# A change to a kernel

A Trainium2 kernel in raw Bass. Each change is traced through the code before it is run; then its result is given, and at the end why.

## The inputs

From the reference program:

~~~python
D_MODEL = 1024
BATCH = 1
SEQ = 256
DEPTH = 2
N_MIXERS = 3
N_HEADS = 8
HEAD_DIM = D_MODEL // N_HEADS
ROT_DIM = HEAD_DIM // 4
ROPE_THETA = 500000.0
MOBA_BLOCK = 256
MOBA_TOPK = 3
Q_CHUNK = 16
POOL_WINDOWS = (2, 4, 8, 16)
N_POOL_GROUPS = len(POOL_WINDOWS)
POOL_GROUP_DIM = D_MODEL // N_POOL_GROUPS
CONV_WIDTH = 3
D_FF = 4 * D_MODEL
NORM_EPS = 1e-6
NEG_INF = -1e30
CHUNK = 64
N_A_LAYERS = DEPTH // 2
N_B_LAYERS = DEPTH - N_A_LAYERS
MLA_HEADS = 8
Q_LORA = 384
KV_LORA = 256
NOPE_DIM = 128
ROPE_DIM = 64
V_DIM = 128
ROPE_THETA_2 = 10000.0
Q_BLOCK = 128
B_HEADS = 16
B_HEAD_DIM = 64
LEFT_CHUNKS = 8
BAND = (LEFT_CHUNKS + 1) * CHUNK
MAX_REL = 256
REL_TABLE = MAX_REL + CHUNK
D_FF_2 = -(-8 * D_MODEL // (3 * 256)) * 256
EPS = 1e-6
_drawn_inputs = setup_inputs
def setup_inputs(seed=0):
    out = dict(first_inputs(seed))
    for name, value in second_inputs(seed + 1).items():
        if name != "x":
            out[name + "_2"] = value
    return out
def setup_inputs(seed=0):
    import zlib
    import numpy as np
    out = dict(_drawn_inputs(seed))
    spreads = {}
    factors = {'norm_mix': 4.478, 'mla_g_q_2': 4.225, 'b_rel_table_2': 3.767}
    for name, (base, spread) in spreads.items():
        noise = np.random.default_rng([zlib.crc32(name.encode()), seed]).standard_normal(out[name].shape)
        drawn = base * np.exp(spread * noise) if base else spread * noise
        out[name] = __import__('jax').numpy.asarray(drawn.astype(out[name].dtype))
    for name, factor in factors.items():
        out[name] = (out[name] * factor).astype(out[name].dtype)
    return out
~~~

## The kernel

This version passes the check below. Parts that the changes do not touch are left out, as marked.

~~~python
from contextlib import ExitStack
import concourse.bass as bass
from concourse import mybir
F32 = mybir.dt.float32
F32R = mybir.dt.float32r
I32 = mybir.dt.int32
ALU = mybir.AluOpType
ACT = mybir.ActivationFunctionType
P = 128
T = 256
TT = T // P
D = 1024
KT = D // P
DFF1 = 4 * D
DFF2 = 2816
W = 2048
SLOTS = 4
HALF = 512
FC = 256
EPS = 1e-6
# ... lines 21 to 29 left out
H1, HD1, ROT1 = 8, 128, 16
QL, KVL, ROT2 = 384, 256, 32
REL = 320
C_IDENT = 0
# ... lines 34 to 36 left out
C_BAND = C_CHUNKED + T
C_ONES = C_BAND + 4 * 3 * P
NCONST = C_ONES + P
CHUNKS = []
def plan():
    def add(kind, n, width=W):
        first = len(CHUNKS)
# ... lines 44 to 46 left out
        first = len(CHUNKS)
# ... lines 48 to 54 left out
        first = len(CHUNKS)
# ... lines 56 to 61 left out
    at = {}
# ... lines 63 to 79 left out
AT = plan()
# ... lines 81 to 103 left out
NORMS = ["mix0", "mlp0", "mix1", "mlp1", "final", "pre0", "lora", "post0", "fpre0", "fpost0",
         "kvsrc", "post1", "fpre1", "fpost1"]
NORM = {name: i for i, name in enumerate(NORMS)}
def two_blocks(nc, a, out):
    with ExitStack() as ctx:
        def sb(name, shape, dt=F32):
            return ctx.enter_context(nc.sbuf_tensor(name, shape, dt))
        def sem(name):
            return ctx.enter_context(nc.semaphore(name))
# ... lines 113 to 116 left out
        xs = sb("xs", [P, TT, D])
        junk = sb("junk", [P, D])
        act_hi = sb("act_hi", [P, KT, T], F32R)
        act_lo = sb("act_lo", [P, KT, T], F32R)
        rows = sb("rows", [P, ROW_SLOTS, D])
        const = sb("const", [P, NCONST])
        arena = sb("arena", [P, 8192])
# ... lines 124 to 129 left out
        NA = ROT1 + ROT2
        ang = sb("ang", [P, TT, NA])
        turns = sb("turns", [P, TT, NA])
        red = sb("red", [P, TT, NA])
        red2 = sb("red2", [P, TT, NA])
        cos = sb("cos", [P, TT, NA])
# ... lines 136 to 148 stand in the diff
        relu = arena[:, 0:512]
        hf = arena[:, 512:1024]
        gate = arena[:, 1024:1536]
        bias = arena[:, 0:2048].rearrange("p (a n) -> p a n", a=8)
        probs = sb("probs", [P, 3, 3 * P])
        probsT = sb("probsT", [P, 2, 3 * P])
        V = xs
        V2 = arena[:, 2048:4096].rearrange("p (t n) -> p t n", t=TT)
        ident = const[:, C_IDENT:C_IDENT + P]
# ... lines 158 to 160 left out
        ps = ctx.enter_context(nc.psum_tensor("ps", [P, 8 * HALF], F32))
        def bank(b, lo=0, hi=HALF):
            return ps[:, b * HALF + lo:b * HALF + hi]
# ... lines 164 to 166 left out
        w_used = sem("w_used")
        row_loaded = [sem(f"row_loaded{s}") for s in range(ROW_SLOTS)]
        first_row_loaded = sem("first_row_loaded")
        row_used = sem("row_used")
# ... lines 171 to 182 left out
        x_ready = sem("x_ready")
        squares = sem("squares")
        var_ready = sem("var_ready")
        root_ready = sem("root_ready")
        xs_ready = sem("xs_ready")
        turned = sem("turned")
        act_hi_ready = sem("act_hi_ready")
        act_lo_ready = sem("act_lo_ready")
        acc_part = sem("acc_part")
        pool_part = sem("pool_part")
        scale_ready = sem("scale_ready")
# ... lines 194 to 196 left out
        qkv_v = sem("qkv_copied_dve")
        roped = sem("roped")
        heads_turned = sem("heads_turned")
# ... lines 200 to 211 stand in the diff
        kn_copied = sem("kn_copied")
        v_copied = sem("v_copied")
        kT_copied = sem("kT_copied")
        vs_copied = sem("vs_copied")
        qT_copied = sem("qT_copied")
        class Ffn:
            def __init__(self, name, first):
                self.first = first
                self.scaled = sem(name + "_scaled")
                self.act_done = sem(name + "_act_done")
                self.h_done = sem(name + "_h_done")
                self.hi_done = sem(name + "_hi_done")
                self.lo_done = sem(name + "_lo_done")
# ... lines 225 to 230 stand in the diff
                self.normed = sem(name + "_normed")
                self.p_turned = sem(name + "_p_turned")
                self.p_copied = sem(name + "_p_copied")
                self.mixed = sem(name + "_mixed")
                self.o_hi = sem(name + "_o_hi")
                self.o_lo = sem(name + "_o_lo")
        mlp = [Ffn("mlp0", AT["mlp0"]), Ffn("mlp1", AT["mlp1"])]
        ffn = [Ffn("ffn0", AT["ffn0"]), Ffn("ffn1", AT["ffn1"])]
# ... lines 239 to 244 stand in the diff
                "pre1": 7, "fpre1": 8}
        XSR = {"mix0": 0, "mlp0": 1, "mix1": 2, "mlp1": 3, "pre0": 4, "lora": 5, "fpre0": 6,
               "kvsrc": 7, "pre1": 8, "fpre1": 9}
        ACTN = {"mix0": 0, "mlp0": 1, "mix1": 2, "mlp1": 3, "pre0": 4, "lora": 5, "fpre0": 6,
                "kvsrc": 7, "pre1": 8, "fpre1": 9}
        ACC = {"wo": 0, "mlp0": 1, "mlp1": 2, "mwo": 3, "ffn0": 4, "bwo": 5, "ffn1": 6}
# ... lines 251 to 257 stand in the diff
            return h, t, slice(h * HALF, (h + 1) * HALF)
        def act_quarter(acts, name, p):
            h, t, _ = quarter(name, p)
            return acts[:, 4 * h:4 * h + 4, t * P:(t + 1) * P]
# ... lines 262 to 267 stand in the diff
        w_down1 = a["mlp_w_down"].rearrange("l (n k p) f -> l n p k f", p=P, k=2)
        w_gate2 = a["ffn_w_gate_2"].rearrange("l (k p) (n f) -> l n p k f", p=P, f=FC)
        w_up2 = a["ffn_w_up_2"].rearrange("l (k p) (n f) -> l n p k f", p=P, f=FC)
# ... lines 271 to 315 left out
        def row(name, lo=0, hi=D):
            return rows[:, ROW[name] % ROW_SLOTS, lo:hi]
        def wait_row(eng, name):
            if name == "mix0":
                eng.wait_ge(first_row_loaded, 16)
            else:
                eng.wait_ge(row_loaded[ROW[name] % ROW_SLOTS], ROW_LANDED[name])
# ... lines 323 to 397 left out
        BOTH = "both token tiles"
        def norm_stat(name, t, what, lo=0, hi=1):
            n = 2 * NORM[name]
            return stat[:, what, n:n + 2, 0] if t is BOTH else stat[:, what, n + t, lo:hi]
        def squares_after(name, t):
            n = 2 * NORM[name] + t + 1
            if NORM[name] > NORM["lora"]:
                n += 2
            elif name == "lora":
                n += t + 1
            return n
# ... lines 409 to 467 left out
        def _(act):
# ... lines 469 to 479 left out
            def hi_before(c):
                while cursor[0] < NCH and PREV[cursor[0]] < c:
                    hi_next()
# ... lines 483 to 486 left out
            def sum_squares(name, t, src, width, col=0):
                nc.scalar.activation(junk[:, col * HALF:col * HALF + width], src, ACT.Square,
                                     accum_out=norm_stat(name, t, 0, col, col + 1)).then_inc(squares, 1)
            def root(name, t, width=1):
                count = 2 if t is BOTH else 1
                act.wait_ge(var_ready, 2 * NORM[name] + (2 if t is BOTH else t + 1))
                nc.scalar.activation(norm_stat(name, t, 2, 0, width), norm_stat(name, t, 1, 0, width),
                                     ACT.Sqrt).then_inc(root_ready, count)
            def stats(name):
                for t in range(TT):
                    act.wait_ge(x_ready, x_done(name, t))
                    if t:
                        act.wait_ge(squares, squares_after(name, 0))
                    sum_squares(name, t, x[:, t, :], D)
                root(name, BOTH)
            def copy_turned(name):
                for p in range(4):
                    act.wait_ge(turned, 4 * TURN[name] + p + 1)
                    nc.scalar.activation(act_quarter(act_hi, name, p), bank(4 + p).rearrange("p (k t) -> p k t", t=P),
                                         ACT.Copy).then_inc(act_hi_ready, 1)
            def attention(at, w_o):
                pairs = at.heads == 16
                for h in range(at.heads + 3):
# ... lines 510 to 515 left out
                    if 0 <= g < at.heads and (not pairs or g % 2):
                        act.wait_ge(at.mixed, g + 1)
                        k = g // 2 if pairs else g
                        nc.scalar.activation(act_hi[:, k, :], bank(7, 0, T), ACT.Copy).then_inc(at.o_hi, 1)
                    if h < at.heads:
                        act.wait_ge(at.maxed, h + 1)
                        for t in range(TT):
# ... lines 523 to 529 stand in the diff
                        preload(ACT.Sqrt)
                    if due(cursor[0], w_o, h, at.heads):
                        hi_next()
            def mlp_layer(f, layer):
                n0 = f.first
                def head(i, first):
                    act.wait_ge(w_used, n0 + 1 if first else i * 2 + n0)
# ... lines 537 to 539 left out
                def tail(i, first, last=False):
                    act.wait_ge(f.h_done, i + 1)
                    if not first and not last:
                        act.wait_ge(w_used, i * 2 + (n0 + 1))
# ... lines 544 to 619 left out
            for b in range(4):
                act.wait_ge(pooled, b + 1)
                nc.scalar.activation(act_hi[:, 2 * b:2 * b + 2, :].rearrange("p k t -> p (k t)"), bank(4 + b),
                                     ACT.Copy).then_inc(act_hi_ready, 1)
            hi_before(AT["pool"])
            copy_turned("mlp1")
# ... lines 626 to 674 stand in the diff
            copy_turned("fpre0")
            stats("fpre0")
            preload(ACT.Silu)
            ffn_layer(ffn[0])
            hi_before(ffn[0].first + 32)
# ... lines 680 to 683 left out
            act.wait_ge(diagonal_ready, 2 * SPREAD["kvsrc"] + 2)
            for n in range(2):
                c = AT["kvv"] + 2 * n
                hi_before(c + 1)
                act.wait_ge(w_used, c + 2)
                nc.scalar.activation(V2[:, 0, n * HALF:(n + 1) * HALF], bank(2 * n), ACT.Copy,
                                     scale=norm_stat("kvsrc", 0, 6)).then_inc(vs_copied, 1)
# ... lines 691 to 701 left out
        def _(dve):
            cursor = [0]
            links = [0]
            def link(ins):
                links[0] += 1
                ins.then_inc(chain, 1)
                dve.wait_ge(chain, links[0])
# ... lines 709 to 712 left out
            def lo_before(c):
                while cursor[0] < NCH and PREV[cursor[0]] < c:
                    lo_next()
# ... lines 716 to 719 left out
            def mean_square(name, t, widths=(D,), before=None):
                dve.wait_ge(squares, squares_after(name, 1 if t is BOTH else t))
                for i, w in enumerate(widths):
                    ins = nc.vector.tensor_scalar(norm_stat(name, t, 1, i, i + 1), norm_stat(name, t, 0, i, i + 1),
                                                  norm_stat(before, t, 4) if before else 1.0 / w, EPS,
                                                  ALU.mult, ALU.add)
                ins.then_inc(var_ready, 2 if t is BOTH else 1)
# ... lines 727 to 742 left out
            def scaled(dst, src, name, t, gain, col=0):
                return nc.vector.scalar_tensor_tensor(out=dst, in0=src, scalar=norm_stat(name, t, 6, col, col + 1),
                                                      in1=gain, op0=ALU.mult, op1=ALU.mult)
            def norm(name):
                inverse_root(name, BOTH)
                wait_row(dve, name)
                for p in range(4):
                    h, t, cols = quarter(name, p)
# ... lines 751 to 764 left out
            def late_roots(name, square=False):
                inverse_root(name, BOTH)
                if square:
                    link(nc.vector.tensor_tensor(norm_stat(name, BOTH, 4), norm_stat(name, BOTH, 6),
                                                 norm_stat(name, BOTH, 6), ALU.mult))
                else:
                    dve.sem_inc(scale_ready, 2)
            def gained(name, p):
# ... lines 773 to 784 stand in the diff
                for p in range(4):
                    dve.wait_ge(act_hi_ready, 4 * ACTN[name] + p + 1)
                    nc.vector.tensor_tensor(act_quarter(act_lo, name, p), bank(4 + p).rearrange("p (k t) -> p k t", t=P),
                                            act_quarter(act_hi, name, p).bitcast(F32), ALU.subtract)\
                        .then_inc(act_lo_ready, 1)
            def residual(done, acc, scales=None, then=None):
                for p in range(4):
                    h, t, cols = quarter(then, p)
                    dve.wait_ge(*((acc_part, 3 * acc + p + 1) if p < 3 else (w_used, done)))
                    part = bank(2 * t + h)
                    if scales:
                        ins = nc.vector.scalar_tensor_tensor(out=x[:, t, cols], in0=part,
                                                             scalar=norm_stat(scales, t, 4),
                                                             in1=x[:, t, cols], op0=ALU.mult, op1=ALU.add)
                    else:
                        ins = nc.vector.tensor_tensor(x[:, t, cols], x[:, t, cols], part, ALU.add)
                    ins.then_inc(x_ready, 1)
                    if then:
                        gained(then, p)
            def post(name, before=None, then=None):
                wait_row(dve, name)
                for t in range(TT):
# ... lines 807 to 809 left out
                    for h in range(2):
                        cols = slice(h * HALF, (h + 1) * HALF)
# ... lines 812 to 817 left out
            def rope(src, dst, c, s, n, tmp):
                x1, x2 = src
                y1, y2 = dst
                nc.vector.tensor_tensor(tmp[0], x1, c, ALU.mult)
                nc.vector.tensor_tensor(tmp[1], x2, s, ALU.mult)
                nc.vector.tensor_tensor(tmp[2], x2, c, ALU.mult)
                link(nc.vector.tensor_tensor(tmp[3], x1, s, ALU.mult))
                nc.vector.tensor_tensor(y1, tmp[0], tmp[1], ALU.subtract)
                return nc.vector.tensor_tensor(y2, tmp[2], tmp[3], ALU.add)
            def attention(at, masks, w_o):
                pairs = at.heads == 16
                for h in range(at.heads + 4):
                    if h < at.heads:
# ... lines 831 to 833 left out
                        for t in range(TT):
                            lo, hi = (0, P) if t == 0 else (P, 3 * P)
                            ins = nc.vector.tensor_tensor_reduce(
# ... lines 837 to 844 stand in the diff
                        c = at.col + 2 * g
                        link(nc.vector.reciprocal(soft[:, 3, c:c + 2], soft[:, 2, c:c + 2]))
                        for t in range(TT):
                            lo, hi = (0, P) if t == 0 else (P, 3 * P)
                            ins = nc.vector.tensor_scalar(probs[:, g % 3, lo:hi], probs[:, g % 3, lo:hi],
# ... lines 850 to 852 left out
                    if 0 <= g < at.heads and (not pairs or g % 2):
                        k = g // 2 if pairs else g
                        dve.wait_ge(at.o_hi, k + 1)
                        nc.vector.tensor_tensor(act_lo[:, k, :], bank(7, 0, T), act_hi[:, k, :].bitcast(F32),
                                                ALU.subtract).then_inc(at.o_lo, 1)
                    if h and due(cursor[0], w_o, h - 1, at.heads):
                        lo_next()
            def hidden_lo(f, i, last=False):
                hi, lo = (last_hhi, last_hlo) if last else (hhi, hlo)
                dve.wait_ge(f.hi_done, i + 1)
# ... lines 863 to 869 stand in the diff
                    if not first:
                        dve.wait_ge(f.lo_done, i)
                    nc.vector.tensor_tensor(hf, relu, relu, ALU.mult).then_inc(f.h_done, 1)
                lo_before(n0)
# ... lines 874 to 876 left out
                with dve.Fori(0, (NM - 2) // 2) as n:
                    for u in range(2):
                        i = n * 2 + 1 + u
                        square(i)
                        for m in (3 + 2 * u + extra, 4 + 2 * u + extra):
# ... lines 882 to 887 stand in the diff
            def ffn_layer(f, name):
                n0 = f.first
                def scale_gate(i, value, first=False):
                    dve.wait_ge(w_used, value)
                    if not first:
                        dve.wait_ge(f.act_done, i)
                    nc.vector.tensor_tensor(by_token(gate), by_token(bank(4)), scales_2, ALU.mult)\
                        .then_inc(f.scaled, 1)
                def gated(i, value, first=False):
                    dve.wait_ge(f.act_done, i + 1)
                    dve.wait_ge(w_used, value)
                    if not first:
                        dve.wait_ge(f.lo_done, i)
                    nc.vector.tensor_tensor(hf, relu, bank(5), ALU.mult).then_inc(f.h_done, 1)
# ... lines 902 to 954 left out
            for n in range(6):
# ... lines 956 to 960 left out
                if n < 4:
                    dve.wait_ge(qkv_v, n + 1)
                    dve.wait_ge(qkv_a, n + 1)
                    v4 = qk_tok[:, :, n * HALF:(n + 1) * HALF].rearrange("p t (h d) -> p t h d", d=HD1)
                    halves = (v4[:, :, :, 0:ROT1], v4[:, :, :, ROT1:2 * ROT1])
                    tmp = [rope_tmp[:, q, 0:TT * 4 * ROT1].rearrange("p (t h d) -> p t h d", t=TT, d=ROT1)
# ... lines 967 to 979 left out
            for b in range(4):
                dve.wait_ge(act_hi_ready, 4 * ACTN["mix1"] + b + 1)
                nc.vector.tensor_tensor(act_lo[:, 2 * b:2 * b + 2, :].rearrange("p k t -> p (k t)"), bank(4 + b),
                                        act_hi[:, 2 * b:2 * b + 2, :].rearrange("p k t -> p (k t)").bitcast(F32),
                                        ALU.subtract).then_inc(act_lo_ready, 1)
            lo_before(AT["pool"])
            wait_row(dve, "pool_scale")
            for p in range(4):
                h, t, cols = quarter("mlp1", p)
                dve.wait_ge(*((pool_part, p + 1) if p < 3 else (w_used, AT["pool"] + 1)))
                link(nc.vector.tensor_tensor(xs[:, t, cols], bank(2 * t + h), row("pool_scale")[:, cols], ALU.mult))
                nc.vector.tensor_tensor(x[:, t, cols], x[:, t, cols], xs[:, t, cols], ALU.add).then_inc(x_ready, 1)
                gained("mlp1", p)
# ... lines 993 to 1063 stand in the diff
            split_turned("fpre0")
            diagonals("fpre0")
            ffn_layer(ffn[0], "fpre0")
            lo_before(ffn[0].first + 32)
# ... lines 1068 to 1070 left out
            dve.wait_ge(turned, 4 * TURN["kvsrc"] + 4)
# ... lines 1072 to 1074 left out
            for j in range(4):
                lo_before(AT["kvk"] + j)
                dve.wait_ge(w_used, AT["kvk"] + j + 1)
# ... lines 1078 to 1102 left out
        def _(pe):
            def wait_chunk(value):
                pe.wait_ge(lo_ready, value)
            def product(dst, left, right, start, stop, **kw):
                nc.tensor.matmul(dst, lhsT=left[0], rhs=right[0], start=start, stop=False, **kw)
                nc.tensor.matmul(dst, lhsT=left[0], rhs=right[1], start=False, stop=False, **kw)
                return nc.tensor.matmul(dst, lhsT=left[1], rhs=right[0], start=False, stop=stop, **kw)
            def slot(c):
                s = SLOT[c]
                return (whi[:, s, :], wlo[:, s, :])
            def cols(w, lo, hi):
# ... lines 1114 to 1123 stand in the diff
                    for k in range(k0, k1):
                        ins = nc.tensor.transpose(bank(4 + p, (k - k0) * P, (k - k0 + 1) * P),
                                                  xs[:, t, k * P:(k + 1) * P], ident)
                    ins.then_inc(turned, 1)
            def wait_acts(name, count=4):
                pe.wait_ge(act_lo_ready, 4 * ACTN[name] + count)
# ... lines 1130 to 1325 left out
            for n, (h, t) in enumerate(QUARTERS):
# ... lines 1327 to 1333 left out
                ins.then_inc(pool_part if n < 3 else w_used, 1)
# ... lines 1335 to 1337 left out
            for t in range(TT):
                for j in range(4):
                    c = AT["wa"] + j
                    wait_chunk(c + 1)
                    if j % 2 == 0:
# ... lines 1343 to 1395 stand in the diff
                    for k in range(2):
                        vals = tuple(w[:, k * D:(k + 1) * D].rearrange("p (h d) -> p h d", d=256)[:, :, 128:256]
# ... lines 1398 to 1405 stand in the diff
                nc.tensor.matmul(o, lhsT=qT[:, h, t * P:(t + 1) * P], rhs=kT[:, h, keys(t)], start=True, stop=False)
                lo = 64 * (h % 2)
                return nc.tensor.matmul(o, lhsT=qrT[lo:lo + 64, h // 2, t * P:(t + 1) * P],
                                        rhs=krT[lo:lo + 64, keys(t)], start=False, stop=True)
# ... lines 1410 to 1413 left out
            for j in range(4):
# ... lines 1415 to 1418 left out
                tiles_out(slot(c), 4 + j % 2, "kvsrc" if j == 0 else None).then_inc(w_used, 1)
# ... lines 1420 to 1438 left out
                tiles_out(slot(c), 4 + j % 2, "pre1" if j == 0 else None).then_inc(w_used, 1)
# ... lines 1440 to 1466 left out
        at = C_BAND + g * 3 * P
# ... lines 1468 to 1490 left out
~~~

## The check

Each version is built for the chip and then run in the instruction-level simulator with its race detector on. The run must end, and the outputs must be finite and agree with the reference within bounds. A version can fail by a data race, a semaphore race, a deadlock, NaN or inf, wrong values, a read of memory that it has not written, or a refusal by the build. The simulator fills memory that was never written with NaN and refuses most reads of bytes that still belong to an earlier tile. The race detector takes semaphore waits and drains, with what follows from them, as order. Queue order serves between TensorE's matmuls and transposes, except in the row-tile case below; on another engine it does not order a compute instruction's write after an earlier compute instruction's read, whatever the distance. It also counts as data races, when nothing orders them, two engines on one PSUM bank and 32-partition quadrant, reads included; two matmuls from different row tiles of one tiling mode into one bank and quadrant; and two Pool instructions in which different Q7 cores both read or both write the same 16 partitions, the cores being counted from each operand's start partition. A wait on an engine's compute instruction covers its earlier compute instructions. Most reads of SBUF or PSUM bytes last written under another tensor's name are refused, padding included.

## Change 1, to the kernel above

~~~diff
--- before.py
+++ after.py
@@ -136,13 +136,14 @@
         sin = sb("sin", [P, TT, NA])
         stat = sb("stat", [P, 7, 2 * len(NORMS), 2])
         scale_row = sb("scale_row", [P, T])
+        q_scale = sb("q_scale", [P, 2, TT])
         table = sb("table", [P, 10])
         soft = sb("soft", [P, 4, 2 * (8 + 8 + 16)])
         qk_tok = arena[:, 0:4096].rearrange("p (t n) -> p t n", t=TT)
         qT = arena[:, 4096:6144].rearrange("p (h t) -> p h t", t=T)
         kT = arena[:, 6144:8192].rearrange("p (h t) -> p h t", t=T)
         rope_tmp = junk[:, 0:1024].rearrange("p (a n) -> p a n", a=4)
-        lora = arena[:, 0:1408].rearrange("p (t n) -> p t n", t=TT)
+        key_row = arena[:, 0:512].rearrange("p (a t) -> p a t", a=2)
         qr_tok = arena[:, 1408:2432].rearrange("p (t n) -> p t n", t=TT)
         qrT = arena[:, 2432:3456].rearrange("p (h t) -> p h t", t=T)
         krT = arena[:, 3456:3712]
@@ -200,12 +201,13 @@
         heads_copied = sem("heads_copied")
         pooled = sem("pooled")
         acc_wa = sem("acc_wa")
-        lora_a = sem("lora_copied_act")
-        lora_v = sem("lora_copied_dve")
+        key_diagonals = sem("key_diagonals")
+        key_rows_made = sem("key_rows_made")
+        key_rows_copied = sem("key_rows_copied")
+        kr_scaled = sem("kr_scaled")
         kr_copied = sem("kr_copied")
         kr_roped = sem("kr_roped")
         qn_copied = sem("qn_copied")
-        qr_copied = sem("qr_copied")
         qr_turned = sem("qr_turned")
         qr_roped = sem("qr_roped")
         qrT_copied = sem("qrT_copied")
@@ -225,6 +227,7 @@
         class Attn:
             def __init__(self, name, heads, scale, first_col):
                 self.heads, self.scale, self.col = heads, scale, first_col
+                self.by_row = None
                 self.scored = sem(name + "_scored")
                 self.maxed = sem(name + "_maxed")
                 self.exped = sem(name + "_exped")
@@ -239,6 +242,7 @@
         moba = Attn("moba", 8, 128.0 ** -0.5, 0)
         mla = Attn("mla", 8, 192.0 ** -0.5, 16)
         chk = Attn("chk", 16, 64.0 ** -0.5, 32)
+        mla.by_row = q_scale
         XR = {"mix0": 0, "mlp0": 1, "mix1": 2, "mlp1": 3, "final": 4, "pre0": 5, "fpre0": 6,
               "kvsrc": 7, "pre1": 7, "fpre1": 8}
         TURN = {"mix0": 0, "mlp0": 1, "mlp1": 2, "pre0": 3, "lora": 4, "fpre0": 5, "kvsrc": 6,
@@ -251,7 +255,8 @@
         BY_QUARTERS = ("mlp0", "mix1", "mlp1", "final", "pre0")
         def x_done(name, t):
             return 4 * XR[name] + (3 + t if name in BY_QUARTERS else 2 * (t + 1))
-        BY_TILES = ("fpre0", "kvsrc", "pre1", "fpre1")
+        BY_TILES = ("lora", "fpre0", "kvsrc", "pre1", "fpre1")
+        TAKEN_AT = {"pre0": "final"}
         SPREAD = {"fpre0": 0, "kvsrc": 1, "fpre1": 2}
         def quarter(name, p):
             h, t = (p % 2, p // 2) if name in BY_TILES else (p // 2, p % 2)
@@ -262,6 +267,10 @@
         def by_token(ap):
             return ap.rearrange("p (f t) -> p f t", t=T)
         scales_2 = scale_row[:, :].unsqueeze(1).broadcast_to([P, 2, T])
+        key_scales_2 = key_row[:, 0, :].unsqueeze(1).broadcast_to([P, 2, T])
+        def lora_acc(t, lo, hi):
+            at = (2 * t + 1) * HALF - 352
+            return ps[:, at + lo:at + hi]
         block = ctx.enter_context(nc.Block())
         w_qkv = a["attn_w_qkv"][0].rearrange("(h k p) (n f) -> h n p k f", h=2, p=P, f=HALF)
         w_up1 = a["mlp_w_up"].rearrange("l (k p) (n f) -> l n p k f", p=P, f=FC)
@@ -523,7 +532,8 @@
                             lo, hi = (0, P) if t == 0 else (P, 3 * P)
                             c = at.col + 2 * h + t
                             nc.scalar.activation(probs[:, h % 3, lo:hi], probs[:, h % 3, lo:hi], ACT.Exp,
-                                                 bias=soft[:, 1, c:c + 1], scale=at.scale,
+                                                 bias=soft[:, 1, c:c + 1],
+                                                 scale=at.scale if at.by_row is None else at.by_row[:, 0, t:t + 1],
                                                  accum_out=soft[:, 2, c:c + 1])\
                                 .then_inc(at.exped, 1)
                     if h == at.heads - 1:
@@ -626,49 +636,64 @@
             stats("mlp1")
             mlp_layer(mlp[1], 1)
             hi_before(mlp[1].first + 31)
+            copy_turned("pre0")
+            hi_before(AT["wa"])
             stats("final")
-            copy_turned("pre0")
-            stats("pre0")
-            hi_before(AT["wa"])
-            act.wait_ge(scale_ready, 4)
-            act.wait_ge(acc_wa, 1)
-            nc.scalar.activation(lora[:, 0, :], ps[:, HALF - 352:HALF + 352], ACT.Copy, scale=norm_stat("pre0", 0, 6)).then_inc(lora_a, 1)
             for t in range(TT):
-                act.wait_ge(*((lora_v, 1) if t else (lora_a, 1)))
-                sum_squares("lora", t, lora[:, t, 0:QL], QL, 0)
-                sum_squares("lora", t, lora[:, t, QL:QL + KVL], KVL, 1)
-                root("lora", t, 2)
-                if t == 0:
-                    hi_before(AT["wa"] + 2)
+                act.wait_ge(x_ready, x_done("pre0", t))
+                act.wait_ge(squares, squares_after("pre0", t) - 1)
+                sum_squares("pre0", t, x[:, t, :], D)
+            root("pre0", 0)
+            root("pre0", 1)
+            def lora_squares(t):
+                act.wait_ge(xs_ready, 4 * XSR["lora"] + 2 * t + 2)
+                act.wait_ge(squares, squares_after("lora", t) - 2)
+                sum_squares("lora", t, lora_acc(t, 0, QL), QL, 0)
+                sum_squares("lora", t, lora_acc(t, QL, QL + KVL), KVL, 1)
+            def copy_lora(t):
+                act.wait_ge(turned, 4 * TURN["lora"] + 2 * t + 1)
+                nc.scalar.activation(act_hi[:, 0:4, t * P:(t + 1) * P],
+                                     bank(4 + 2 * t).rearrange("p (k t) -> p k t", t=P), ACT.Copy)\
+                    .then_inc(act_hi_ready, 1)
+                act.wait_ge(turned, 4 * TURN["lora"] + 2 * t + 2)
+                nc.scalar.activation(act_hi[:, 4, t * P:(t + 1) * P], bank(5 + 2 * t, 0, P), ACT.Copy)\
+                    .then_inc(act_hi_ready, 1)
+                nc.scalar.activation(krT[:, t * P:(t + 1) * P], bank(5 + 2 * t, P, 2 * P), ACT.Copy)\
+                    .then_inc(kr_copied, 1)
+            hi_before(AT["wa"] + 1)
+            copy_lora(0)
+            lora_squares(0)
+            hi_before(AT["wa"] + 2)
+            copy_lora(1)
+            lora_squares(1)
+            act.wait_ge(var_ready, 2 * NORM["lora"] + 2)
+            nc.scalar.activation(stat[:, 2, 2 * NORM["lora"]:2 * NORM["lora"] + 2, :],
+                                 stat[:, 1, 2 * NORM["lora"]:2 * NORM["lora"] + 2, :], ACT.Sqrt)\
+                .then_inc(root_ready, 2)
             preload(ACT.Exp)
-            for t in range(TT):
-                act.wait_ge(turned, 4 * TURN["lora"] + t + 1)
-                nc.scalar.activation(act_hi[:, 0:4, t * P:(t + 1) * P],
-                                     bank(4 + t).rearrange("p (k t) -> p k t", t=P), ACT.Copy)\
-                    .then_inc(act_hi_ready, 1)
-            for t in range(TT):
-                act.wait_ge(turned, 4 * TURN["lora"] + t + 3)
-                nc.scalar.activation(act_hi[:, 4, t * P:(t + 1) * P], bank(6 + t, 0, P), ACT.Copy)\
-                    .then_inc(act_hi_ready, 1)
-                nc.scalar.activation(krT[:, t * P:(t + 1) * P], bank(6 + t, P, 2 * P), ACT.Copy)\
-                    .then_inc(kr_copied, 1)
-            for j in range(2):
-                c = AT["uq"] + j
-                hi_before(c)
-                act.wait_ge(w_used, c + 1)
+            def copy_q(j, b0):
+                act.wait_ge(w_used, AT["uq"] + j + 1)
                 for b in range(2):
                     h = 4 * j + 2 * b
-                    nc.scalar.activation(qT[:, h:h + 2, :].rearrange("p h t -> p (h t)"), bank((0, 6)[j] + b),
+                    nc.scalar.activation(qT[:, h:h + 2, :].rearrange("p h t -> p (h t)"), bank(b0 + b),
                                          ACT.Copy).then_inc(qn_copied, 1)
+            def copy_values(j):
+                act.wait_ge(w_used, AT["ukv"] + j + 1)
+                for t in range(TT):
+                    nc.scalar.activation(V[:, t, j * HALF:(j + 1) * HALF], bank(2 + t), ACT.Copy,
+                                         scale=norm_stat("lora", t, 6, 1, 2)).then_inc(v_copied, 1)
+            hi_before(AT["uqr"])
+            hi_before(AT["uqr"] + 1)
+            copy_q(0, 2)
+            hi_before(AT["uq"] + 1)
+            copy_q(1, 6)
+            act.wait_ge(root_ready, 2 * NORM["lora"] + 2)
+            act.wait_ge(key_diagonals, 4)
+            copy_values(0)
             copy_qr(act, 0)
             copy_qr(act, 1)
-            for j in range(2):
-                c = AT["ukv"] + j
-                hi_before(c)
-                act.wait_ge(w_used, c + 1)
-                for b in range(2):
-                    nc.scalar.activation(kT[:, 4 * j + 2 * b:4 * j + 2 * b + 2, :].rearrange("p h t -> p (h t)"),
-                                         bank(b), ACT.Copy).then_inc(kn_copied, 1)
+            hi_before(AT["uq"] + 2)
+            copy_values(1)
             attention(mla, AT["mwo"])
             hi_before(AT["mwo"] + 2)
             post_stats(act, sum_squares, root, "post0", AT["mwo"] + 4, ACC["mwo"])
@@ -773,12 +798,14 @@
                 h, t, cols = quarter(name, p)
                 if p == 0:
                     wait_row(dve, name)
-                dve.wait_ge(x_ready, 4 * XR[name] + p + 1 if name in BY_QUARTERS + BY_TILES else x_done(name, t))
+                level = TAKEN_AT.get(name, name)
+                dve.wait_ge(x_ready, 4 * XR[level] + p + 1 if name in BY_QUARTERS + BY_TILES else x_done(name, t))
                 nc.vector.tensor_tensor(xs[:, t, cols], x[:, t, cols], row(name)[:, cols], ALU.mult)\
                     .then_inc(xs_ready, 1)
                 if p == 3:
                     dve.wait_ge(xs_ready, 4 * XSR[name] + 4)
-                    release_row()
+                    if name not in TAKEN_AT:
+                        release_row()
             def release_row():
                 dve.sem_inc(row_used, 1)
             def split_turned(name):
@@ -837,8 +864,12 @@
                                 probs[:, h % 3, lo:hi], bank(4 + h % 2, lo, hi), mask[t],
                                 1.0, MIN32, ALU.add, ALU.max, soft[:, 0, c + t:c + t + 1])
                         link(ins)
-                        nc.vector.tensor_scalar(soft[:, 1, c:c + 2], soft[:, 0, c:c + 2], -at.scale, None,
-                                                ALU.mult).then_inc(at.maxed, 1)
+                        if at.by_row is None:
+                            nc.vector.tensor_scalar(soft[:, 1, c:c + 2], soft[:, 0, c:c + 2], -at.scale, None,
+                                                    ALU.mult).then_inc(at.maxed, 1)
+                        else:
+                            nc.vector.tensor_tensor(soft[:, 1, c:c + 2], soft[:, 0, c:c + 2], at.by_row[:, 1, :],
+                                                    ALU.mult).then_inc(at.maxed, 1)
                     g = h - 1
                     if 0 <= g < at.heads:
                         dve.wait_ge(at.exped, 2 * g + 2)
@@ -863,7 +894,7 @@
                 nc.vector.tensor_tensor(lo[:, :, :].rearrange("p k t -> p (k t)"), hf,
                                         hi[:, :, :].rearrange("p k t -> p (k t)").bitcast(F32),
                                         ALU.subtract).then_inc(f.lo_done, 1)
-            def mlp_layer(f):
+            def mlp_layer(f, between=None):
                 n0 = f.first
                 def square(i, first=False):
                     dve.wait_ge(f.act_done, i + 1)
@@ -882,6 +913,8 @@
                             lo_part(SLOT[n0 + m], W, n * 4 + (n0 + m + 1))
                         hidden_lo(f, i)
                 cursor[0] = n0 + 31 + extra
+                if between:
+                    between()
                 square(NM - 1)
                 hidden_lo(f, NM - 1, True)
                 lo_before(n0 + 2 * (NM - 1))
@@ -993,71 +1026,115 @@
             release_row()
             split_turned("mlp1")
             late_roots("mlp1", square=True)
-            mlp_layer(mlp[1])
+            def both_gains():
+                wait_row(dve, "final")
+                wait_row(dve, "pre0")
+                link(nc.vector.tensor_tensor(row("pre0"), row("pre0"), row("final"), ALU.mult))
+            mlp_layer(mlp[1], both_gains)
             lo_before(mlp[1].first + 31)
-            residual(mlp[1].first + 32, ACC["mlp1"], "mlp1")
-            wait_row(dve, "final")
+            residual(mlp[1].first + 32, ACC["mlp1"], "mlp1", then="pre0")
+            split_turned("pre0")
+            lo_before(AT["wa"])
             inverse_root("final", BOTH)
+            link(nc.vector.tensor_tensor(norm_stat("final", BOTH, 4), norm_stat("final", BOTH, 6),
+                                         norm_stat("final", BOTH, 6), ALU.mult))
+            link(nc.vector.tensor_scalar(norm_stat("final", BOTH, 4), norm_stat("final", BOTH, 4), 1.0 / D, None,
+                                         ALU.mult))
             for p in range(4):
                 h, t, cols = quarter("pre0", p)
-                scaled(x[:, t, cols], x[:, t, cols], "final", t, row("final")[:, cols]).then_inc(x_ready, 1)
-                gained("pre0", p)
-            release_row()
-            split_turned("pre0")
-            late_roots("pre0")
-            lo_before(AT["wa"])
-            wait_row(dve, "lora")
+                nc.vector.tensor_tensor(x[:, t, cols], x[:, t, cols], row("final")[:, cols], ALU.mult)\
+                    .then_inc(x_ready, 1)
+            dve.wait_ge(x_ready, 4 * XR["pre0"] + 4)
+            dve.sem_inc(row_used, 2)
+            mean_square("pre0", 0, before="final")
+            mean_square("pre0", 1, before="final")
             for t in range(TT):
-                if t == 1:
-                    lo_before(AT["wa"] + 2)
-                    dve.wait_ge(w_used, AT["wa"] + 4)
-                    nc.vector.tensor_scalar(lora[:, 1, :], ps[:, D + HALF - 352:D + HALF + 352],
-                                            norm_stat("pre0", 1, 6), None, ALU.mult).then_inc(lora_v, 1)
-                dve.wait_ge(*((lora_v, 1) if t else (lora_a, 1)))
-                inverse_root("lora", t, (QL, KVL))
-                scaled(xs[:, t, 0:QL], lora[:, t, 0:QL], "lora", t, row("lora", 0, QL), 0)
-                link(scaled(xs[:, t, QL:QL + KVL], lora[:, t, QL:QL + KVL], "lora", t, row("lora", QL, QL + KVL), 1))
-                if t == 1:
-                    dve.sem_inc(xs_ready, 1)
+                inverse_root("pre0", t, mean=False, before="final")
+                link(nc.vector.tensor_tensor(norm_stat("pre0", t, 4, 0, 1), norm_stat("pre0", t, 6),
+                                             norm_stat("pre0", t, 6), ALU.mult))
+                link(nc.vector.tensor_scalar(norm_stat("pre0", t, 4, 1, 2), norm_stat("pre0", t, 4, 0, 1), 1.0 / KVL,
+                                             None, ALU.mult))
+                link(nc.vector.tensor_scalar(norm_stat("pre0", t, 4, 0, 1), norm_stat("pre0", t, 4, 0, 1), 1.0 / QL,
+                                             None, ALU.mult))
+            for t in range(TT):
+                link(nc.vector.tensor_scalar(x[:, t, :], x[:, t, :], norm_stat("final", t, 6), None, ALU.mult))
+            def lora_gained(t):
+                nc.vector.tensor_tensor(xs[:, t, 0:QL + KVL], lora_acc(t, 0, QL + KVL), row("lora", 0, QL + KVL),
+                                        ALU.mult).then_inc(xs_ready, 1)
                 k0 = QL + KVL
                 tmp = [junk[:, D - (q + 1) * ROT2:D - q * ROT2] for q in range(4)]
-                link(rope((lora[:, t, k0:k0 + ROT2], lora[:, t, k0 + ROT2:k0 + 2 * ROT2]),
+                link(rope((lora_acc(t, k0, k0 + ROT2), lora_acc(t, k0 + ROT2, k0 + 2 * ROT2)),
                           (xs[:, t, k0:k0 + ROT2], xs[:, t, k0 + ROT2:k0 + 2 * ROT2]),
                           cos[:, t, ROT1:NA], sin[:, t, ROT1:NA], ROT2, tmp))
-                nc.vector.tensor_copy(xs[:, t, k0 + 64:k0 + 128], xs[:, t, k0:k0 + 64])\
-                    .then_inc(xs_ready, 1 if t == 0 else 2)
+                nc.vector.tensor_copy(xs[:, t, k0 + 64:k0 + 128], xs[:, t, k0:k0 + 64]).then_inc(xs_ready, 1)
+            def split_lora(t):
+                for p, (k0, k1) in ((2 * t, (0, 4)), (2 * t + 1, (4, 5))):
+                    dve.wait_ge(act_hi_ready, 4 * ACTN["lora"] + p + 1)
+                    nc.vector.tensor_tensor(
+                        act_lo[:, k0:k1, t * P:(t + 1) * P],
+                        bank(4 + p, 0, (k1 - k0) * P).rearrange("p (k t) -> p k t", t=P),
+                        act_hi[:, k0:k1, t * P:(t + 1) * P].bitcast(F32), ALU.subtract)\
+                        .then_inc(act_lo_ready, 1)
+            wait_row(dve, "lora")
+            dve.wait_ge(acc_wa, 1)
+            lora_gained(0)
+            lo_before(AT["wa"] + 1)
+            split_lora(0)
+            lo_before(AT["wa"] + 2)
+            dve.wait_ge(w_used, AT["wa"] + 4)
+            lora_gained(1)
+            dve.wait_ge(xs_ready, 4 * XSR["lora"] + 4)
             release_row()
-            for p in range(4):
-                h, t, _ = quarter("lora", p)
-                k0, k1 = (4, 5) if h else (0, 4)
-                dve.wait_ge(act_hi_ready, 4 * ACTN["lora"] + p + 1)
-                if h:
-                    dve.wait_ge(kr_copied, t + 1)
-                nc.vector.tensor_tensor(
-                    act_lo[:, k0:k1, t * P:(t + 1) * P],
-                    bank(4 + p, 0, (k1 - k0) * P).rearrange("p (k t) -> p k t", t=P),
-                    act_hi[:, k0:k1, t * P:(t + 1) * P].bitcast(F32), ALU.subtract)\
-                    .then_inc(act_lo_ready, 1)
+            split_lora(1)
+            def lora_stat(k):
+                return stat[:, k, 2 * NORM["lora"]:2 * NORM["lora"] + 2, :]
+            dve.wait_ge(squares, squares_after("lora", 1))
+            link(nc.vector.tensor_tensor(lora_stat(1), lora_stat(0),
+                                         stat[:, 4, 2 * NORM["pre0"]:2 * NORM["pre0"] + 2, :], ALU.mult))
+            nc.vector.tensor_scalar(lora_stat(1), lora_stat(1), EPS, None, ALU.add).then_inc(var_ready, 2)
             lo_before(AT["uqr"])
+            dve.wait_ge(root_ready, 2 * NORM["lora"] + 2)
+            link(nc.vector.reciprocal(lora_stat(3), lora_stat(2)))
+            link(nc.vector.tensor_tensor(lora_stat(4), lora_stat(3), lora_stat(3), ALU.mult))
+            link(nc.vector.tensor_tensor(lora_stat(5), lora_stat(4), lora_stat(1), ALU.mult))
+            link(nc.vector.tensor_scalar(lora_stat(5), lora_stat(5), -0.5, 1.5, ALU.mult, ALU.add))
+            link(nc.vector.tensor_tensor(lora_stat(5), lora_stat(5), lora_stat(3), ALU.mult))
+            for t in range(TT):
+                ins = nc.vector.tensor_scalar(norm_stat("lora", t, 6, 0, 2), norm_stat("lora", t, 5, 0, 2),
+                                              norm_stat("pre0", t, 6), None, ALU.mult)
+            link(ins)
+            nc.vector.tensor_scalar(q_scale[:, 0, :], norm_stat("lora", BOTH, 6), mla.scale, None, ALU.mult)
+            nc.vector.tensor_scalar(q_scale[:, 1, :], norm_stat("lora", BOTH, 6), -mla.scale, None, ALU.mult)
+            for t in range(TT):
+                nc.vector.tensor_scalar(probs[:, t, 0:P], ident, norm_stat("lora", t, 6, 1, 2), None, ALU.mult)\
+                    .then_inc(key_diagonals, 1)
+                nc.vector.tensor_scalar(probs[:, t, P:2 * P], ident, norm_stat("pre0", t, 6), None, ALU.mult)\
+                    .then_inc(key_diagonals, 1)
+            def rope_queries(t):
+                v4 = qr_tok[:, t, :].rearrange("p (h d) -> p h d", d=64)
+                u4 = bank(t).rearrange("p (h d) -> p h d", d=64)
+                tmp = [rope_tmp[:, q, :].rearrange("p (h d) -> p h d", d=ROT2) for q in range(4)]
+                link(rope((u4[:, :, 0:ROT2], u4[:, :, ROT2:64]), (v4[:, :, 0:ROT2], v4[:, :, ROT2:64]),
+                          cos[:, t, ROT1:NA].unsqueeze(1).broadcast_to([P, 8, ROT2]),
+                          sin[:, t, ROT1:NA].unsqueeze(1).broadcast_to([P, 8, ROT2]), ROT2, tmp))
             dve.wait_ge(w_used, AT["uqr"] + 1)
-            for t in range(TT):
-                link(nc.vector.tensor_copy(qr_tok[:, t, :], bank(2 + t)))
-            dve.sem_inc(qr_copied, 1)
-            lo_before(AT["uq"])
-            for t in range(TT):
-                v4 = qr_tok[:, t, :].rearrange("p (h d) -> p h d", d=64)
-                halves = (v4[:, :, 0:ROT2], v4[:, :, ROT2:64])
-                tmp = [rope_tmp[:, q, :].rearrange("p (h d) -> p h d", d=ROT2) for q in range(4)]
-                link(rope(halves, halves, cos[:, t, ROT1:NA].unsqueeze(1).broadcast_to([P, 8, ROT2]),
-                          sin[:, t, ROT1:NA].unsqueeze(1).broadcast_to([P, 8, ROT2]), ROT2, tmp))
+            rope_queries(0)
+            lo_before(AT["uqr"] + 1)
+            rope_queries(1)
             dve.sem_inc(qr_roped, 1)
+            dve.wait_ge(key_rows_made, 1)
+            nc.vector.tensor_copy(key_row[:, :, :].rearrange("p a t -> p (a t)"), bank(5))\
+                .then_inc(key_rows_copied, 1)
             lo_before(AT["uq"] + 1)
+            dve.wait_ge(key_rows_copied, 1)
+            nc.vector.tensor_tensor(krT, krT, key_row[:, 1, :], ALU.mult).then_inc(kr_scaled, 1)
             for j in range(2):
-                c = AT["ukv"] + j
-                lo_before(c)
-                dve.wait_ge(w_used, c + 1)
-                for t in range(TT):
-                    nc.vector.tensor_copy(V[:, t, j * HALF:(j + 1) * HALF], bank(2 + t)).then_inc(v_copied, 1)
+                dve.wait_ge(w_used, AT["ukv"] + j + 1)
+                for b in range(2):
+                    nc.vector.tensor_tensor(kT[:, 4 * j + 2 * b:4 * j + 2 * b + 2, :], by_token(bank(6 * j + b)),
+                                            key_scales_2, ALU.mult).then_inc(kn_copied, 1)
+                if j == 0:
+                    lo_before(AT["uq"] + 2)
             attention(mla, lambda h: (chunked[:, P:T], chunked), AT["mwo"])
             lo_before(AT["mwo"] + 2)
             post("post0", None, "fpre0")
@@ -1114,10 +1191,10 @@
                 return (w[0][:, lo:hi], w[1][:, lo:hi])
             def acts(k, lo=0, hi=T):
                 return (act_hi[:, k, lo:hi], act_lo[:, k, lo:hi])
-            def turn(name, blocks=((0, 4), (4, 8))):
+            def turn(name, blocks=((0, 4), (4, 8)), parts=range(4)):
                 if name == "mix0":
                     pe.wait_ge(const_loaded, 16)
-                for p in range(4):
+                for p in parts:
                     h, t, _ = quarter(name, p)
                     pe.wait_ge(xs_ready, 4 * XSR[name] + p + 1)
                     k0, k1 = blocks[h]
@@ -1343,53 +1420,53 @@
                         wait_acts("pre0", 2 + j)
                     for k in range(2):
                         for b, (lo, hi) in enumerate(((0, 352), (352, 704))):
-                            at = (2 * t + 1) * HALF + (b - 1) * 352
-                            ins = product(ps[:, at:at + 352], acts(2 * j + k, t * P, (t + 1) * P),
+                            ins = product(lora_acc(t, lo, hi), acts(2 * j + k, t * P, (t + 1) * P),
                                           cols(slot(c), k * 704 + lo, k * 704 + hi),
                                           start=j == 0 and k == 0, stop=j == 3 and k == 1, skip_group_check=True)
                     if t == 1:
                         ins.then_inc(w_used, 1)
+                        if j == 1:
+                            turn("lora", blocks=((0, 4), (4, 6)), parts=(0, 1))
                 if t == 0:
                     ins.then_inc(acc_wa, 1)
-            turn("lora", blocks=((0, 4), (4, 6)))
-            wait_acts("lora")
-            pe.wait_ge(kr_copied, 2)
-            pe.wait_ge(lora_a, 1)
-            pe.wait_ge(lora_v, 1)
+            turn("lora", blocks=((0, 4), (4, 6)), parts=(2, 3))
             c = AT["uqr"]
             wait_chunk(c + 1)
+            pe.wait_ge(squares, squares_after("lora", 0))
             for t in range(TT):
+                wait_acts("lora", 2 * t + 2)
                 for k in range(3):
-                    ins = product(bank(2 + t), acts(k, t * P, (t + 1) * P),
+                    ins = product(bank(t), acts(k, t * P, (t + 1) * P),
                                   cols(slot(c), k * HALF, (k + 1) * HALF), start=k == 0, stop=k == 2)
             ins.then_inc(w_used, 1)
+            pe.wait_ge(kr_copied, 2)
+            pe.wait_ge(squares, squares_after("lora", 1))
             for j in range(2):
                 c = AT["uq"] + j
                 wait_chunk(c + 1)
                 for h in range(4):
                     for k in range(3):
                         at = k * HALF + h * P
-                        ins = product(bank((0, 6)[j] + h // 2, (h % 2) * T, (h % 2 + 1) * T),
+                        ins = product(bank((2, 6)[j] + h // 2, (h % 2) * T, (h % 2 + 1) * T),
                                       cols(slot(c), at, at + P), acts(k), start=k == 0, stop=k == 2)
                 ins.then_inc(w_used, 1)
+            pe.wait_ge(key_diagonals, 4)
+            for n in range(2):
+                for t in range(TT):
+                    ins = nc.tensor.matmul(bank(5, n * T + t * P, n * T + (t + 1) * P),
+                                           lhsT=const[:, C_ONES:C_ONES + P], rhs=probs[:, t, n * P:(n + 1) * P],
+                                           start=True, stop=True)
+            ins.then_inc(key_rows_made, 1)
             pe.wait_ge(qr_roped, 1)
-            for j in range(4):
-                for t in range(TT):
-                    ins = nc.tensor.transpose(bank(4 + j // 2, (j % 2) * T + t * P, (j % 2) * T + (t + 1) * P),
-                                              qr_tok[:, t, j * P:(j + 1) * P], ident)
-                if j % 2:
-                    ins.then_inc(qr_turned, 1)
             for j in range(2):
                 c = AT["ukv"] + j
                 wait_chunk(c + 1)
-                pe.wait_ge(qn_copied, 2)
-                pe.wait_ge(qr_copied, 1)
+                pe.wait_ge(qn_copied, 2 * j + 2)
                 if j:
-                    pe.wait_ge(kn_copied, 2)
                     pe.wait_ge(v_copied, 2)
                 for h in range(4):
                     for k in range(2):
-                        product(bank(h // 2, (h % 2) * T, (h % 2 + 1) * T),
+                        product(bank(6 * j + h // 2, (h % 2) * T, (h % 2 + 1) * T),
                                 cols(slot(c), k * D + h * 256, k * D + h * 256 + 128), acts(3 + k),
                                 start=k == 0, stop=k == 1)
                 for t in range(TT):
@@ -1398,8 +1475,17 @@
                                      for w in slot(c))
                         ins = product(bank(2 + t), acts(3 + k, t * P, (t + 1) * P), vals, start=k == 0, stop=k == 1)
                 ins.then_inc(w_used, 1)
-            pe.wait_ge(qn_copied, 4)
+                if j == 0:
+                    pe.wait_ge(key_rows_copied, 1)
+                    for q in range(4):
+                        for t in range(TT):
+                            ins = nc.tensor.transpose(
+                                bank(4 + q // 2, (q % 2) * T + t * P, (q % 2) * T + (t + 1) * P),
+                                qr_tok[:, t, q * P:(q + 1) * P], ident)
+                        if q % 2:
+                            ins.then_inc(qr_turned, 1)
             pe.wait_ge(qrT_copied, 2)
+            pe.wait_ge(kr_scaled, 1)
             pe.wait_ge(kn_copied, 4)
             pe.wait_ge(v_copied, 4)
             def mla_score(h, t, o):
~~~

### Trace

1. Hunks in diff order.
- Buffers: `q_scale` [P,2,2] is new. `lora` in the arena is replaced by `key_row` at arena 0:512.
- Semaphores: `lora_a`, `lora_v` and `qr_copied` go. `key_diagonals`, `key_rows_made`, `key_rows_copied` and `kr_scaled` come.
- `Attn.by_row` is added; MLA's Exp takes a per-partition scale from `q_scale`.
- "lora" joins `BY_TILES`, `TAKEN_AT` is added, and `lora_acc` names PSUM columns in banks 0-3.
- ScalarE: order of final/pre0 statistics, `copy_lora`, `lora_squares`, `copy_q`, `copy_values`.
- VectorE: `gained` level, `by_row` maximum, `between` in `mlp_layer`, merged gains, deferred norms, `lora_gained`, `split_lora`, lora statistics, diagonals, rope from PSUM, key scaling.
- TensorE: `turn(parts=...)`, early lora transposes, uqr into banks 0/1, uq into 2/3 and 6/7, ones-matmul into bank 5, ukv keys into `6 * j + b`, later query transposes.

2. Counts for the final/pre0 part. Is `x_ready` consistent? The mlp1 residual brings it from 16 to 20, and `x_done("final", t)` is 19, 20. The gain product brings it to 24; `x_done("pre0", t)` is 23, 24. `gained("pre0")` now waits 17..20 through `TAKEN_AT`. Squares: final ends at 10; pre0 waits 10 and 11 and ends at 12; `mean_square` waits 11 and 12. These agree.

3. Does the in-place `x = x * row("final")` overwrite x while something reads it? `gained` at p==3 still executes `dve.wait_ge(xs_ready, 4 * XSR[name] + 4)`, because only the release became conditional, so VectorE's own reads are done. ScalarE's final squares precede the root that `inverse_root("final", BOTH)` needs. The later `x * norm_stat("final", t, 6)` follows `mean_square("pre0", 1, ...)`, which needs both pre0 squares. Closed. The body of `inverse_root` with `before` is left out.

4. Rows. `both_gains` waits for two rows and writes `row("pre0")` under `link`. The old code also held "final" and "pre0" together, and the releases still total two. The DMA issue lines are left out, so the earlier wait point cannot be traced fully.

5. PSUM accumulators. `lora_acc(0,...)` starts at 512-352=160 and ends at 864, banks 0/1; t=1 is 1184..1888, banks 2/3. The matmul ranges (0,352) and (352,704) break exactly at 512 and 1536, as before. VectorE reads t=0 after `acc_wa` 1. ScalarE's squares of t=0 wait `xs_ready` 4*5+2=22, which is the increment on `tensor_copy`, after every VectorE read of banks 0/1. uqr writes banks 0/1 only after `squares` reaches `squares_after("lora", 0)`=14, which is 12 plus two. Closed.

6. Early transposes. Parts 0 and 1 with "lora" in `BY_TILES` give (h,t)=(0,0) and (1,0), into banks 4 and 5. By t==1, `wait_acts("pre0", 2 + j)` has reached 4 at j=2 in the t=0 pass, so the pre0 splits have finished with banks 4-7. `copy_lora(0)` writes only token columns 0:128 of `act_hi`; the remaining wa matmuls read columns 128:256. Does it hit live activations? No: the t=0 matmuls precede these transposes on TensorE, and `copy_lora` waits on `turned`.

7. Bank 5 after the transposes, for t=0. ScalarE in `copy_lora(0)` issues: wait `turned` 17, copy bank 4; wait `turned` 18, copy `bank(5 + 2 * t, 0, P)` to `act_hi[:, 4, ...]` with `.then_inc(act_hi_ready, 1)`; then copy `bank(5 + 2 * t, P, 2 * P)` to `krT` with `.then_inc(kr_copied, 1)`. ACTN["lora"] is 5, so the first two increments bring `act_hi_ready` to 21 and 22.
VectorE in `split_lora(0)` for p=1 waits `act_hi_ready` 4*5+1+1=22 and then reads `bank(4 + p, 0, ...)`, bank 5 columns 0:128.
Is the `krT` copy ordered with that read? The wait is met by the copy before the `krT` copy. A wait on a compute instruction covers it and the engine's earlier compute instructions, not later ones. Both instructions span all 128 partitions, so they share bank 5 in every quadrant; disjoint columns do not help.

8. Could another wait order them? The removed split loop had `if h: dve.wait_ge(kr_copied, t + 1)` between the `act_hi_ready` wait and this read. `split_lora` has no such line. The p=0 subtract intervenes on VectorE but is no wait on `kr_copied`. `lo_before(AT["wa"] + 1)` stands before `split_lora(0)`, and ScalarE's matching `hi_before(AT["wa"] + 1)` stands before `copy_lora(0)`, so needing those splits would not cover the later `krT` copy. In the other direction, ScalarE does not wait for `act_lo_ready` before that copy. The pair is unordered.

9. The same at t=1: `copy_lora(1)` raises `act_hi_ready` to 24 and then reads bank 7 columns 128:256; `split_lora(1)` with p=3 waits 24 and reads bank 7 columns 0:128. Nothing between them names `kr_copied`; `lora_gained(1)` and the `xs_ready` wait come before the transposes. The Trainium skill's PSUM page states that ScalarE-read with VectorE-read on one bank and quadrant raises `PSUM_COLLISION`, even at disjoint columns.

10. Remaining places, briefly. The lora squares write `junk` 0:384 and 512:768, while the rope temporaries are at 896:1024: disjoint. `rope_queries` uses all of `junk`, but only after VectorE waited for `squares` 16. `probs` diagonals are two [P,128] blocks per t, read by the ones-matmul after `key_diagonals` 4.

11. `key_row` at arena 0:512 ends before `qr_tok` at 1408. Its writer, the bank 5 copy, waits `key_rows_made`; the transposes into bank 4 and 5 wait `key_rows_copied`. TensorE's second ukv round waits `qn_copied` 4 before banks 6/7 and `v_copied` 2 before banks 2/3. Algebraically, uq stays unscaled and is scaled in Exp, keys by both factors in `key_row[:, 0]`, and values by lora stat 6. No wrong value is seen.

12. Weighing: no printed wait forms a cycle, and the counts agree. The fault is the lost `kr_copied` wait in `split_lora`: ScalarE's `krT` copy and VectorE's subtract read bank 5 (and bank 7 for t=1) with nothing ordering them. It is unordered on every schedule, and a detector that counts reads on one bank and quadrant should report it. The forecast is a data race on a PSUM bank.

Verdict before the run: it fails with a data race (chance of passing: 4 in 100).

### Result

The version failed with a data race.

~~~text
PsumBankConflict: PSUM bank conflict (core 0): DVE READ(ps) and the earlier Activation READ(ps) both use PSUM bank 5, partitions 0-31, and nothing orders them: the earlier instruction is Activation instruction #241 and engine DVE is only synchronized with Activation instructions through #240.
Prior Instruction I-897 : ACT Activation out=[dt.float32@arena_set+3456:[[8192, 128], [1, 128]]] in=[dt.float32@ps_set+2688:[[4096, 128], [1, 128]], 0, 1, 0] func=ActivationFunctionType.Copy  update:S[kr_copied]++1
Current Instruction I-2001 : DVE TensorTensor wait:S[act_hi_ready]>=22 out=[dt.float32r@act_lo_set+1024:[[2048, 128], [1, 128]]] in=[dt.float32@ps_set+2560:[[4096, 128], [1, 128]], dt.float32@act_hi_set+1024:[[2048, 128], [1, 128]]] op=AluOpType.subtract  update:S[act_lo_ready]++1
~~~

## Trying a fix

Steps 7 to 9 found it: Activation #241 is the `krT` copy that raises `kr_copied`, while the DVE subtract waits only for `act_hi_ready` 22, reaching #240. Both read bank 5. The repair restores the `kr_copied` wait for both token tiles, bank 7 included.

~~~diff
--- before.py
+++ after.py
@@ -1071,4 +1071,6 @@
                 for p, (k0, k1) in ((2 * t, (0, 4)), (2 * t + 1, (4, 5))):
                     dve.wait_ge(act_hi_ready, 4 * ACTN["lora"] + p + 1)
+                    if k0:
+                        dve.wait_ge(kr_copied, t + 1)
                     nc.vector.tensor_tensor(
                         act_lo[:, k0:k1, t * P:(t + 1) * P],
~~~

For p=1 and p=3, `k0` is 4, so VectorE waits for `kr_copied` 1 and 2, raised by ScalarE's last read of bank 5 and bank 7. ScalarE reaches each copy after `turned`, without needing the split, so no cycle appears. The counts come from one engine in order. The remaining risk is a later fault hidden by this one, perhaps resting on left-out lines; the printed handoffs look sound. Chance of passing: 77 in 100.

The patched version passed the check.

The pass confirms the cause and the count 1; the bank 7 wait, count 2, was not tested alone. It cures the race, giving up only the overlap with the `krT` copy (not run on a chip). "ScalarE's last read of bank 5 and bank 7" is false: `copy_q(1, 6)` reads bank 7 later. "without needing the split" holds per tile: `copy_lora(1)` follows `lora_gained(1)`, hence `split_lora(0)`. Neither closes a cycle.

## Why change 1 failed

The check's text decides it: two engines on one PSUM bank and quadrant conflict when nothing orders them, reads included, and a wait on a compute instruction covers it and the engine's earlier compute instructions, not the next. Before the change, `if h: dve.wait_ge(kr_copied, t + 1)` ordered the same pair of reads, which then stood in banks 6 and 7.

A chip would be harmed if the reads overlap: the Trainium skill's PSUM page records error status 1004 and mostly wrong data (not run for this kernel).

The trace in hindsight. Steps 7 and 8 decided it, and both hold: the pairing of count and copy, and the removed wait. Step 8's remark on `lo_before` and `hi_before` rested on `lo_next` and `hi_next`, whose bodies are left out. Step 9 extended the fault to bank 7; the message does not show that pair, but the patched version also covers it.

Recounted and agreeing: 17 and 18 for `turned`, 22 for `xs_ready`, 14 and 16 for `squares`, 160 to 864 and 1184 to 1888 for `lora_acc`. Step 4's doubt about the row loads and step 3's about `inverse_root` are settled for the simulator by the patched version, which keeps those lines and passed.

To carry over. When a rewrite splits or moves a PSUM evacuation loop, list the waits of the removed loop. For two engines reading one bank and quadrant, check that a wait, or what follows from one, covers the earlier engine's last read in that phase and not only the reads before it, even when the columns are disjoint.
